# Two conditioned layers: gated matrix attention, latent attention, and convolutional feed-forward blocks

A Trainium2 kernel in Tile, and a series of changes to it. Each change is traced through the code, then its result is given.

The kernel streams weights from HBM through `Stream`, whose rings assign each raw tile to a tag such as `raw`, `acc`, `ar` or `u`. ScalarE and VectorE split each fp32 weight into a high and a low float32r part, and `mm3` combines three TensorE products into one PSUM tile. `_split` loads raw tiles ahead of use, and for every group of four `v` weights `_sum` forms combinations on VectorE before they are split. Side work runs as Python generators that `tick` resumes between matmul groups: `bg` for activations, and `bg2` for the modulation vectors of `ada_all`, which reads the `bc` tiles in `acc` and the weight tiles in `ar`. Tile inserts the semaphores and gives slots to the tiles of one tag in the code's order of first writes, so the place where a generator is resumed decides which tile is ahead in line.

## The inputs

The reference program's inputs, by name, type and shape:

~~~text
x: float32 [1, 256, 1024]
c: float32 [1, 1024]
ctx: float32 [1, 256, 1024]
c_ctx: float32 [1024]
ada_w: float32 [2, 1024, 6144]
ada_b: float32 [2, 6144]
ln_g: float32 [2, 2, 1024]
ln_b: float32 [2, 2, 1024]
ffn_w_in: float32 [2, 1024, 5632]
ffn_conv_w: float32 [2, 3, 2816]
ffn_conv_b: float32 [2, 2816]
ffn_w_out: float32 [2, 2816, 1024]
m_w_up: float32 [1, 1024, 2048]
m_conv_w: float32 [1, 3, 2048]
m_conv_b: float32 [1, 2048]
m_w_qk: float32 [1, 2048, 2048]
m_w_v: float32 [1, 2048, 2048]
m_w_gates: float32 [1, 2, 2048, 8]
m_b_gates: float32 [1, 2, 8]
m_w_og: float32 [1, 1024, 2048]
m_norm_g: float32 [1, 2048]
m_w_out: float32 [1, 2048, 1024]
a_w_dq: float32 [1, 1024, 384]
a_q_norm: float32 [1, 384]
a_w_uq: float32 [1, 384, 1536]
a_w_dkv: float32 [1, 1024, 320]
a_kv_norm: float32 [1, 256]
a_w_ukv: float32 [1, 256, 2048]
a_w_out: float32 [1, 1024, 1024]
g_w_qk: float32 [0, 1024, 1024]
g_w_v: float32 [0, 1024, 1024]
g_w_r: float32 [0, 1024, 1024]
g_w_a1: float32 [0, 2, 1024, 16]
g_w_a2: float32 [0, 2, 16, 512]
g_b_a: float32 [0, 2, 512]
g_norm_g: float32 [0, 1024]
g_w_out: float32 [0, 1024, 1024]
~~~

## The kernel

This version passes the check below. Parts that the changes do not touch are left out, as marked.

~~~python
import numpy as np
from contextlib import ExitStack
import concourse.bass as bass
import concourse.tile as tile
from concourse import mybir
F32 = mybir.dt.float32
F32R = mybir.dt.float32r
I32 = mybir.dt.int32
AF = mybir.ActivationFunctionType
ALU = mybir.AluOpType
AX = mybir.AxisListType
D = 1024
SEQ = 256
CTX = 256
T = SEQ + CTX
DEPTH = 2
GRID_W = 64
EPS = 1e-6
ALPHA = float((2 * DEPTH) ** 0.25)
F = 2816
NF = F // 128
H0 = 4
H1 = 8
DN, DR, DV = 128, 64, 128
ROPE_BASE = 10000.0
NEG = -1e30
CW = 1024
NB, NRAW, NU, NAR, NS = 3, 3, 31, 3, 15
SUMS = 5
AHEAD = 8
QA, QB, QC = 2, 4, 6
PA, PB, PC = 0, 2, 4
VE = {1: (3, 0), 2: (3, 0), 3: (3, 0)}
ADA_T, ADA_Q, ADA_M, ADA_F = 1.25, 1.5, 0.5, 1.2
NUP = 5
GROUPS = ((0, 2), (2, 4), (4, 6), (6, 8))
LOADS = [(c[0], int(c[1])) for c in "a0 r0 r1 x0 r2 a1 r3 r4 x1 a2 x2 x3 a3".split()]
STEPS = [(c[0], int(c[1])) for c in (
    "S0 W0 A0 D3 T0 D6 M0 W1 W2 S1 00 01 W3 W4 A1 03 T1 M1 02 04 10 11 S2 A2 12 T2 M2 13 14 21 "
    "S3 20 A3 24 T3 22 23 M3 31 32 33 34 30").split()]
TAIL = {"mout": 4, "fout0": 6, "aout": 7, "fout1": 6}
WIDE = {"mout": 5, "fout0": 6, "aout": 7, "fout1": 10}
def _stat(w, m, kt0, nkt):
    k = w.shape[0] // 128
    a = w.reshape(k, 128, w.shape[1])[kt0:kt0 + nkt, :, m * 128:(m + 1) * 128]
    return a.transpose(1, 0, 2).reshape(128, nkt * 128)
def _mov(w, kt0, nkt):
    k = w.shape[0] // 128
    return w.reshape(k, 128, w.shape[1])[kt0:kt0 + nkt].transpose(1, 0, 2).reshape(128, -1)
def _plan():
    ids, order = {}, []
    def add(key, cols, wide=False):
        if key not in ids:
            ids[key] = (len(ids), cols)
        order.append((key, wide))
    for m in range(16):
# ... lines 57 to 60 left out
    for p in range(2):
        for j in range(4):
            for n in ("vt2", "v11", "vt3", "vt1"):
                add((n, p, j), 1024)
        for j in range(4):
# ... lines 66 to 102 left out
def _pack(i):
# ... lines 104 to 115 left out
    for key, (n, cols) in ids.items():
# ... lines 117 to 149 left out
        ws[n, :, :cols] = b
    def col(a):
        a = np.asarray(a)
        k = a.shape[-1] // 128
        a = a.reshape(a.shape[:-1] + (k, 128))
        return np.moveaxis(a, -1, 0).reshape(128, -1)
# ... lines 156 to 177 left out
    cl = np.tile(np.arange(GRID_W, dtype=np.float32), rows)
# ... lines 179 to 184 left out
    rope = np.stack([np.tile(cc, (1, H1)), np.tile(ss, (1, H1))], 0).astype(np.float32)
    tok = np.concatenate([i["ctx"][0], i["x"][0]], 0)
    tokT = np.ascontiguousarray(tok.T.reshape(8, 128, T))
    arrays = {
        "ws": ws, "sm": np.ascontiguousarray(sm), "rope": np.ascontiguousarray(rope),
        "tok": np.ascontiguousarray(tok), "tokT": tokT,
        "ada_w": np.ascontiguousarray(i["ada_w"]),
        "adaT": np.ascontiguousarray(i["ada_w"].transpose(0, 2, 1)).reshape(2, 6, 8, 128, D),
        "crow": np.stack([i["c"][0], i["c_ctx"]]),
        "ln_g": np.ascontiguousarray(i["ln_g"]).reshape(4, D),
# ... lines 195 to 197 left out
class Stream:
    def __init__(self, k, ids, order, ws):
        self.k, self.ids, self.order, self.ws = k, ids, order, ws
        self.n = len(order)
        self.nl = self.ns = self.nu = 0
        self.live, self.kept = [], []
        self.limit = self.n
        self.raw, self.hl, self.tags = {}, {}, {}
        self.nsum = 0
        keys = [x[0] for x in order]
        self.bufs = [(0, [("raw", NRAW)] * NRAW)]
        self.bufs.append((keys.index(("vt2", 0, 0)), [("acc", 2)] * 2 + [("ar", NAR)] * NAR + [("u", NU)] * 3 + self.bufs[0][1]))
        self.bufs.append((keys.index(("gates", 0, 0)), self.bufs[0][1]))
        self.bufs.append((keys.index(("fout0", 0, 0)), self.bufs[-1][1] + [("acc", 2)] * 2))
        self.bufs.append((keys.index(("aout", 0, 0)), self.bufs[-1][1] + [("ar", NAR)] * NAR))
    def ring(self, j):
        return [x for x in self.bufs if x[0] <= j][-1]
    def skip(self, n):
        self.nl = self.ns = self.nu = n
    def _room(self):
        if self.nl >= self.n:
            return False
        j0, ring = self.ring(self.nl)
        tag = ring[(self.nl - j0) % len(ring)][0]
        return [self.tags[j] for j in self.raw].count(tag) < [x[0] for x in ring].count(tag)
    def _load(self):
# ... lines 224 to 226 left out
        j0, ring = self.ring(j)
        tag, bufs = ring[(j - j0) % len(ring)]
        t = k.pool.tile([128, CW], F32, tag=tag, name="raw", bufs=bufs)
        if key[0] == "vt4":
            k.nc.sync.dma_start(t, k.t2d[key[1]][key[2]])
            k.nc.gpsimd.dma_start(t, self.ws[n], accum_op=ALU.add)
        elif key[0] != "vt2":
            k.nc.sync.dma_start(t[:, :cols], self.ws[n, :, :cols])
        self.raw[j] = t
        self.tags[j] = tag
        self.nl += 1
    def _sum(self, j):
        key = self.order[j][0]
        if key[0] == "vt1":
            nc = self.k.nc
            t2, b11, b22, b12 = [self.raw[i] for i in range(j - 3, j + 1)]
            nc.vector.tensor_add(b22, b22, b12)
            nc.vector.tensor_add(t2, b22, b11)
            nc.vector.tensor_add(b12, b12, b11)
    def _split(self):
        k, j = self.k, self.ns
        key, wide = self.order[j]
        cols = self.ids[key][1]
        while self.nl <= j:
            self._load()
        self.nsum = max(self.nsum, j)
        while self.nsum < min(j + SUMS, self.n):
            while self.nl <= self.nsum:
                self._load()
            self._sum(self.nsum)
            self.nsum += 1
        raw = self.raw.pop(j)
        if wide:
            h, l = [k.pool.tile([128, CW], F32R, tag="u", name="wu", bufs=NU) for _ in range(2)]
        else:
            w = k.pool.tile([128, 2, CW], F32R, tag="w", name="w", bufs=NB)
            h, l = w[:, 0], w[:, 1]
            self.live.append(j)
        src = raw[:, :cols]
        if key[0] == "gates":
            v = h[:, 0:512].rearrange("p (k x n) -> p k x n", x=2, n=16)
            src = src.rearrange("p (k n) -> p k n", n=16)
            k.nc.scalar.copy(v[:, :, 0], src)
            k.nc.vector.tensor_sub(v[:, :, 1], src, v[:, :, 0])
        else:
            k.nc.scalar.copy(h[:, :cols], src)
            if key[0] == "vt2":
                k.nc.scalar.dma_start(k.t2d[key[1]][key[2]], src)
            k.nc.vector.tensor_sub(l[:, :cols], src, h[:, :cols])
        self.hl[j] = (h, l)
        self.ns += 1
        while self._room():
            self._load()
# ... lines 280 to 291 left out
    def pump(self, limit):
        self.limit = min(limit, self.n)
        while self.ns < self.limit and (self.order[self.ns][1] or len(self.live) < NB):
            self._split()
    def unhold(self, key=None):
        self.kept = [i for i in self.kept if key is not None and self.order[i][0][0] != key]
class K:
    def __init__(self, tc, es, off, a):
        self.tc, self.nc, self.off, self.a = tc, tc.nc, off, a
        self.pool = es.enter_context(tc.tile_pool(name="sb", bufs=1))
        self.psp = es.enter_context(tc.tile_pool(name="ps", bufs=8, space=bass.MemoryType.PSUM))
        self.dr = es.enter_context(tc.tile_pool(name="dr", bufs=1, space=bass.MemoryType.DRAM))
        self.bg, self.bg2, self.acc2, self.late = [], [], 0, []
    def u(self, name="u", dt=F32R):
        return self.pool.tile([128, 2, 512], dt, tag="u", name=name, bufs=NU)
    def uf(self, name="uf"):
        return self.pool.tile([128, 1024], F32, tag="u", name=name, bufs=NU)
    def s2(self, name="s2"):
        return self.pool.tile([128, 512], F32, tag="s2", name=name, bufs=NS)
    def hf(self, name="hf"):
        return self.pool.tile([128, 2, 256], F32R, tag="s2", name=name, bufs=NS)
    def ps(self, name="ps"):
        return self.psp.tile([128, 512], F32, tag="ps", name=name)
    def tiny(self, n, name):
        return self.pool.tile([128, n], F32, tag="tiny%d" % n, name=name, bufs=6 if n < 8 else 4 if n < 16 else 2)
    def mm3(self, out, w, x, start, stop):
        mm = self.nc.tensor.matmul
        mm(out, w[0], x[0], start=start, stop=False)
        mm(out, w[0], x[1], start=False, stop=False)
        mm(out, w[1], x[0], start=False, stop=stop)
    def split(self, hi, lo, src):
        self.nc.scalar.copy(hi, src)
        self.nc.vector.tensor_sub(lo, src, hi)
    def smc(self, name):
        o, n = self.off[name]
        return self.sm[:, o:o + n]
    def step(self, q):
        if q:
            try:
                next(q[0])
            except StopIteration:
                q.pop(0)
    def tick(self, n=1, n2=0):
        for _ in range(n):
            self.step(self.bg)
        self.acc2 += n2
        while self.acc2 >= 1:
            self.step(self.bg2)
            self.acc2 -= 1
    def take_late(self):
        self.bg, self.late = self.bg + self.late, []
    def drain(self):
        while self.bg:
            self.step(self.bg)
    def setup(self):
        nc, p = self.nc, self.pool
        a = self.a
        self.sm = p.tile([128, a["sm"].shape[1]], F32, name="sm")
        nc.sync.dma_start(self.sm, a["sm"])
        b1 = self.smc("ada_b")[:, 8:16]
        nc.vector.tensor_scalar(b1, b1, 1.0, None, op0=ALU.add)
        jp = p.tile([128, 128], I32, tag="s2", name="jp", bufs=NS)
        nc.gpsimd.iota(jp, pattern=[[1, 128]], base=0, channel_multiplier=-1)
        self.ident = p.tile([128, 128], F32, name="ident")
        nc.vector.tensor_scalar(self.ident, jp, 0.0, None, op0=ALU.is_equal)
        self.mask = p.tile([128, 2, 128], F32, name="mask")
        nc.vector.tensor_scalar(self.mask[:, 0], jp, 0.0, NEG, op0=ALU.is_gt, op1=ALU.mult)
        nc.vector.tensor_scalar(self.mask[:, 1], jp, 0.0, NEG, op0=ALU.is_lt, op1=ALU.mult)
        self.k1 = p.tile([128, 1], F32, name="k1")
        nc.vector.memset(self.k1, 1.0)
        self.zero = p.tile([128, 512], F32R, tag="s2", name="zero", bufs=NS)
        nc.vector.memset(self.zero.bitcast(F32), 0.0)
        self.keps = p.tile([128, 1], F32, name="keps")
        nc.vector.memset(self.keps, EPS)
        self.cond = p.tile([128, 8, 2], F32, name="cond")
        nc.scalar.activation(self.cond.rearrange("p a b -> p (a b)"), self.smc("cond"), AF.Silu)
        self.condr = p.tile([128, 8, 4], F32R, name="condr")
        self.split(self.condr[:, :, 0:2], self.condr[:, :, 2:4], self.cond)
        self.mod0 = p.tile([128, 2, 8, 2], F32, name="mod0")
        self.modc = {(0, c): self.mod0[:, c] for c in range(2)}
        self.gd = {}
        self.adav = p.tile([128, 32], F32, name="adav")
        nc.vector.memset(self.adav, 0.0)
        for l in range(2):
            for c in (3, 4) if l == 0 else (0, 1, 3, 4):
                self.modc[l, c] = p.tile([128, 8, 2], F32, name="mod%d%d" % (l, c))
            for c in (2, 5):
                self.gd[l, c] = self.dr.tile([2, D], F32, name="gd%d%d" % (l, c))
    def ada_split(self, g):
        r = []
        for w in self.adaw.pop(g):
            hi, lo = [self.pool.tile([128, 1024], F32R, tag="u", name="adas", bufs=NU) for _ in range(2)]
            self.split(hi, lo, w)
            r.append((hi, lo))
        return r
    def ada_rows(self, g, parts):
# ... lines 388 to 392 left out
        for i, (hi, lo) in enumerate(parts):
            for kk in range(1024 // n):
                k = i * (1024 // n) + kk
                c = slice(kk * n, (kk + 1) * n)
                for x in (hi, lo):
                    nc.tensor.matmul(pr[0:4, :n], self.condr[:, k, :], x[:, c], start=k == 0 and x is hi,
                                     stop=k == 7 and x is lo)
        r = self.s2("adarow")
        nc.scalar.copy(r[0:4, :n], pr[0:4, :n])
        return r
    def ada_T(self, g, r):
        nf = GROUPS[g][1] - GROUPS[g][0]
        pt = self.ps("adat")
        for i in range(2 * nf):
            self.nc.tensor.transpose(pt[:, 4 * i:4 * i + 4], r[0:4, i * 128:(i + 1) * 128], self.ident[0:4, 0:4])
        return pt
# ... lines 409 to 417 left out
    def ada_bg(self, l, c, nconds):
        nc = self.nc
        if c in (2, 5):
            v = self.adav
            col = v[:, 0:8 * nconds].rearrange("p (j k) -> p k j", k=8)
        else:
            col = self.modc[l, c][:, :, 0:nconds]
        for k in range(8):
            w = self.pool.tile([128, 1024], F32, tag="ar", name="ar", bufs=NAR)
            self.pace(w)
            nc.sync.dma_start(w, self.a["adaT"][l, c, k])
            for j in range(nconds):
                if j:
                    yield
                o = self.pool.tile([128, 1024], F32, tag="junk", name="junk", bufs=1) if j + 1 < nconds else w
                nc.vector.scalar_tensor_tensor(o, w, 1.0, self.bc[j], op0=ALU.mult, op1=ALU.mult,
                                               accum_out=col[:, k, j:j + 1])
            yield
        b = self.smc("ada_c")[:, 48 * l + 8 * c:48 * l + 8 * c + 8].unsqueeze(2).to_broadcast([128, 8, nconds])
        nc.vector.scalar_tensor_tensor(col, col, 1.0 if c in (1, 4) else 0.0, b, op0=ALU.add, op1=ALU.add)
        if c in (2, 5):
            t = self.pool.tile([128, 32], F32, tag="adat", name="adat", bufs=1)
            nc.vector.transpose(t, v)
            for q in range(4):
                nc.sync.dma_start(self.gd[l, c].rearrange("j (k q i) -> q (j k) i", q=4, i=32)[q, 0:8 * nconds],
                                  t[32 * q:32 * q + 8 * nconds])
    def pace(self, t):
        k = self.pool.tile([1, 1], F32, tag="tok", name="tok", bufs=6)
        self.nc.scalar.copy(k, self.st.last[0:1, 0:1].bitcast(F32))
        self.nc.gpsimd.tensor_copy(t[0:1, 0:1], k)
    def ada_all(self, items):
        nc = self.nc
        self.bc = []
        for j in range(2):
            r = self.pool.tile([128, 1024], F32, tag="acc", name="bc", bufs=2)
            self.pace(r)
            nc.sync.dma_start(r, self.a["crow"][j:j + 1, :].to_broadcast([128, 1024]))
            nc.scalar.activation(r, r, AF.Silu)
            self.bc.append(r)
        for l, c in items:
            yield from self.ada_bg(l, c, 2 if l == 0 or c < 2 else 1)
        self.bc = None
    def mod_tiles(self, ks):
        nc = self.nc
        sh, sc = self.modc[0, 0], self.modc[0, 1]
# ... lines 463 to 476 left out
    def h_split(self, k):
        h = self.u("hT")
        self.split(h[:, 0, :], h[:, 1, :], self.xT[k])
        self.hT.append(h)
    def start_up(self):
        nc, st = self.nc, self.st
        self.hT = []
        self.xcd = self.dr.tile([16, 128, 512], F32, name="xcd")
        self.xmd = self.dr.tile([16, 128, 512], F32, name="xmd")
        self.t2d = [[self.dr.tile([128, 1024], F32, name="t2d%d%d" % (p, j)) for j in range(4)] for p in range(2)]
        self.xA, self.x1, self.xc = {}, {}, []
        w, ps, raws = [], [], []
        src = self.a["ada_w"][0]
        self.adaw, self.xT = {}, []
        for op, g in LOADS:
            f0, f1 = GROUPS[g] if op != "r" else (0, 0)
            if op == "a":
# ... lines 494 to 496 left out
                for k in range(8):
                    if k % nk == 0:
                        t = self.uf("adaw")
                        self.adaw[g].append(t)
                    ap = bass.AP(tensor=src.tensor, offset=src.offset + k * 128 * 6 * D + f0 * 128,
                                 ap=[[6 * D, 128], [D, 2], [1, wd]])
                    c = k % nk * 2 * wd
                    nc.sync.dma_start(t[:, c:c + 2 * wd].rearrange("p (a b) -> p a b", a=2), ap)
            elif op == "x":
                for i in range(f0, f1):
                    x = self.s2("xT")
                    nc.sync.dma_start(x, self.a["tokT"][i])
                    self.xT.append(x)
            else:
                n, _ = st.ids["up", g, 0]
                r = self.pool.tile([128, 1024], F32, tag="raw" if g < 3 else "ar", name="raw0",
                                   bufs=NRAW if g < 3 else NAR)
                nc.sync.dma_start(r, st.ws[n])
                raws.append(r)
        def wsplit(m):
            if m < 3:
                t = self.pool.tile([128, 2, CW], F32R, tag="w", name="w", bufs=NB)
                h, l = t[:, 0], t[:, 1]
            elif m == 3:
                h, l = [self.pool.tile([128, CW], F32R, tag="acc", name="w0", bufs=2) for _ in range(2)]
            else:
                h, l = [self.pool.tile([128, CW], F32R, tag="u", name="w0", bufs=NU) for _ in range(2)]
            self.split(h, l, raws[m])
            w.append((h, l))
            ps.append(self.ps("up"))
# ... lines 527 to 555 left out
    def conv(self, ps, w3, b, tmp, n):
        nc = self.nc
        nseg = n // 256
        nc.scalar.activation(tmp[:, :n], ps[:, :n], AF.Identity, bias=b, scale=w3[1])
        t3 = tmp[:, :n].rearrange("p (s t) -> p s t", s=nseg)
        p3 = ps[:, :n].rearrange("p (s t) -> p s t", s=nseg)
        nc.vector.scalar_tensor_tensor(t3[:, :, 1:256], p3[:, :, 0:255], w3[0], t3[:, :, 1:256],
                                       op0=ALU.mult, op1=ALU.add)
        nc.vector.scalar_tensor_tensor(t3[:, :, 0:255], p3[:, :, 1:256], w3[2], t3[:, :, 0:255],
                                       op0=ALU.mult, op1=ALU.add)
        nc.scalar.activation(tmp[:, :n], tmp[:, :n], AF.Silu)
    def up_evac(self, m, ps):
        mcw, mcb = self.smc("mcw"), self.smc("mcb")
        raw = self.s2("xr")
        self.nc.scalar.copy(raw, ps)
        j = m // 2
        if m % 2:
            xm = self.u("xm")
            self.split(xm[:, 0], xm[:, 1], ps)
            self.xA[2, j], self.xA[3, j] = xm[:, :, 0:256], xm[:, :, 256:512]
        else:
            self.x1[j] = xm = self.u("x1")
            self.split(xm[:, 0, 0:256], xm[:, 1, 0:256], ps[:, 0:256])
            self.xA[1, j] = xm[:, :, 0:256]
        self.nc.gpsimd.dma_start(self.xmd[m], raw)
        tmp = self.s2("cv")
        self.conv(ps, [mcw[:, j * 16 + m:j * 16 + m + 1] for j in range(3)], mcb[:, m:m + 1], tmp, 512)
        self.nc.gpsimd.dma_start(self.xcd[m], tmp)
    def w_up(self):
        st = self.st
        for m in range(NUP, 16):
            w = st.use(("up", m, 0))
            ps = self.ps("up")
            for k in range(8):
                c = slice(k * 128, (k + 1) * 128)
                self.mm3(ps, (w[0][:, c], w[1][:, c]), (self.hT[k][:, 0], self.hT[k][:, 1]), k == 0, k == 7)
            self.up_evac(m, ps)
    def xc_load(self, k):
        x = self.s2("xcr")
        self.nc.gpsimd.dma_start(x, self.xcd[k])
        u = self.u("xc")
        self.split(u[:, 0], u[:, 1], x)
        self.xc.append(u)
    def tokmm(self, key, s, x, evac, each=None):
        st = self.st
        nk = len(x)
        pss = [self.ps("tok") for _ in range(4)]
        for c in range(nk // 2):
            w = st.use((key, s, c))
            for kk in range(2):
                k = 2 * c + kk
                for t in range(4):
                    ts = slice(t * 128, (t + 1) * 128)
                    cs = slice(kk * 512, (kk + 1) * 512)
                    self.mm3(pss[t], (x[k][:, 0, ts], x[k][:, 1, ts]), (w[0][:, cs], w[1][:, cs]),
                             k == 0, k == nk - 1)
            self.tick(1, ADA_T)
            if each is not None:
                each(s, c)
        for t in range(4):
            evac(s, t, pss[t])
    def w_og(self):
        self.od = self.dr.tile([H0, 4, 128, 512], F32, name="od")
        def evac(s, t, ps):
            o = self.s2("o")
            self.nc.scalar.activation(o, ps, AF.Sigmoid)
            self.nc.scalar.dma_start(self.od[s, t], o)
        for s in range(4):
            self.tokmm("og", s, self.hT, evac)
        self.hT = None
    def x_sums(self):
        nc = self.nc
        a, b = slice(0, 256), slice(256, 512)
        r = {}
        def load(j):
            r[j] = [self.s2("xs1"), self.s2("xs2")]
            for i in range(2):
                nc.gpsimd.dma_start(r[j][i], self.xmd[2 * j + i])
        load(0)
        load(1)
        yield
        for j in range(8):
            x1, x2 = r.pop(j)
            nc.vector.tensor_sub(x2[:, b], x1[:, b], x2[:, b])
            nc.vector.tensor_sub(x1[:, b], x1[:, a], x1[:, b])
            nc.vector.tensor_sub(x1[:, a], x2[:, b], x1[:, a])
            nc.vector.tensor_add(x2[:, a], x2[:, a], x1[:, a])
            yield
            if j < 6:
                load(j + 2)
            u = self.u("s23")
            self.split(u[:, 0], u[:, 1], x1)
            self.xA["S2", j], self.xA["S3", j] = u[:, :, a], u[:, :, b]
            u = self.x1.pop(j)
            self.split(u[:, 0, b], u[:, 1, b], x2[:, b])
            self.xA["S1", j] = u[:, :, b]
            if j % 2 == 0:
                u4 = self.u("s4")
            c = (a, b)[j % 2]
            self.split(u4[:, 0, c], u4[:, 1, c], x2[:, a])
            self.xA["S4", j] = u4[:, :, c]
            yield
    def w_v(self):
        nc, st, A = self.nc, self.st, self.xA
        self.vd = self.dr.tile([H0, 4, 128, 512], F32, name="vd")
        def prod(ps, a, w, h, j):
            for b in range(2):
                ts = slice(b * 128, (b + 1) * 128)
                cs = slice(h * 512, (h + 1) * 512)
                self.mm3(ps[b], (a[:, 0, ts], a[:, 1, ts]), (w[0][:, cs], w[1][:, cs]), j == 0, j == 7)
        def pair(name):
            return [self.ps(name) for _ in range(2)]
        def put(s, t, v):
            nc.gpsimd.dma_start(self.vd[s, t], v)
        for p in range(2):
            p6, p1, p7, p5 = [pair("tok") for _ in range(4)]
            for i in range(4):
                for name, ps, x in (("vt2", p6, "S2"), ("v11", p1, 1), ("vt3", p7, "S3"), ("vt1", p5, "S1")):
                    w = st.use((name, p, i))
                    for h in range(2):
                        prod(ps, A[x, 2 * i + h], w, h, 2 * i + h)
                    self.tick(1)
                    if p == 1 and i and name in ("v11", "vt1"):
                        self.xc_load(len(self.xc))
            u1, u3, u4 = [], [], []
            for b in range(2):
                u = self.s2("u1")
                nc.scalar.copy(u, p1[b])
                u1.append(u)
                u = self.s2("u2")
# ... lines 686 to 691 left out
            for b in range(2):
# ... lines 693 to 695 left out
                put(2 * p + 1, 2 + b, v)
            p2, p4, p3 = pair("tok"), pair("tok"), pair("tok")
            for i in range(4):
                for name, ps, x in (("v21", p2, 2), ("vt4", p4, 3), ("v22", p3, "S4")):
                    w = st.use((name, p, i))
                    for h in range(2):
                        prod(ps, A[x, 2 * i + h], w, h, 2 * i + h)
                    self.tick(1)
                    if p == 1 and len(self.xc) < 16:
                        self.xc_load(len(self.xc))
            for b in range(2):
                nc.vector.tensor_tensor(u1[b], p2[b], u1[b], op=ALU.add)
                put(2 * p, b, u1[b])
            for b in range(2):
                nc.vector.tensor_tensor(u3[b], p4[b], u3[b], op=ALU.add)
                put(2 * p, 2 + b, u3[b])
            for b in range(2):
                nc.vector.tensor_tensor(u4[b], p3[b], u4[b], op=ALU.add)
                put(2 * p + 1, b, u4[b])
        self.xA = None
    def gates(self):
        gp = self.ps("gates")
        w = self.st.use(("gates", 0, 0))[0]
        for k in range(16):
            for x in range(2):
                self.nc.tensor.matmul(gp[0:32], w[:, k * 32:(k + 1) * 32], self.xc[k][:, x],
                                      start=k == 0 and x == 0, stop=k == 15 and x == 1)
        return gp
    def gate_chain(self, gp):
# ... lines 725 to 727 left out
        R = slice(0, 64)
        sel = self.pool.tile([32, 128], F32R, tag="s2", name="sel", bufs=NS)
# ... lines 730 to 766 left out
        self.ad = self.dr.tile([2, 4, 512], F32, name="ad")
# ... lines 768 to 777 left out
        self.gcol = self.pool.tile([128, 2, 4, 64], F32, tag="s2", name="gcol", bufs=NS)
        nc.vector.tensor_copy(self.gcol.rearrange("p a b c -> p (a b c)"), pt)
        yield
    def w_qk(self, h, nt, early=None):
        self.qk = getattr(self, "qk", {})
        for j in range(4):
# ... lines 784 to 797 left out
    def s_mm(self, h):
# ... lines 799 to 814 left out
        S = []
# ... lines 816 to 820 left out
    def head(self, h, S, big=False):
# ... lines 822 to 832 left out
        P = []
        for g in range(3):
            jbs = [0, 1] if g == 0 else [g + 1]
            if big:
                w = self.uf("W")
                W = [w[:, 0:512], w[:, 512:1024]]
            else:
                W = [self.s2("W0"), self.s2("W1")]
# ... lines 841 to 870 left out
            R = self.tiny(4, "R")
# ... lines 872 to 912 left out
    def v_steps(self, h):
        nc = self.nc
        self.vh, self.oh = [], []
        for s in range(4):
            if s % 2 == 0:
                r = self.uf("vr")
            c = slice((s % 2) * 512, (s % 2 + 1) * 512)
            nc.gpsimd.dma_start(r[:, c], self.vd[h, s])
            u = self.u("v")
            self.split(u[:, 0], u[:, 1], r[:, c])
            self.vh.append(u)
            yield
        for s in range(4):
            if s % 2 == 0:
                o = self.uf("oh")
            c = slice((s % 2) * 512, (s % 2 + 1) * 512)
            nc.gpsimd.dma_start(o[:, c], self.od[h, s])
            self.oh.append(o[:, c])
            yield
    def av(self, h):
        nc = self.nc
        PT, v = self.PT, self.vh
        ts = []
        for t in range(4):
            ps = self.ps("av")
            if t < 2:
                blocks = [(PT[0], s, s) for s in range(2)]
            else:
                blocks = [(PT[1], s, s) for s in range(2)] + [(PT[2], s, s + 2) for s in range(2)]
            for n, (u, i, s) in enumerate(blocks):
                c = slice(i * 256 + (t % 2) * 128, i * 256 + (t % 2) * 128 + 128)
                self.mm3(ps, (u[:, 0, c], u[:, 1, c]), (v[s][:, 0], v[s][:, 1]), n == 0, n == len(blocks) - 1)
            ts.append(ps)
        for t in range(4):
            nc.vector.tensor_tensor(self.oh[t], ts[t], self.oh[t], op=ALU.mult)
        r = self.oh
        self.PT = self.vh = self.oh = None
        return r
    def post(self, h, tt):
        nc = self.nc
        ss = self.tiny(4, "ss")
        jk = self.s2("jk")
        for t in range(4):
            nc.scalar.activation(jk, tt[t], AF.Square, accum_out=ss[:, t:t + 1])
        nc.scalar.activation(ss, ss, AF.Sqrt, bias=self.keps, scale=1.0 / 512.0)
        nc.vector.reciprocal(ss, ss)
        for t in range(4):
            nc.vector.tensor_scalar(tt[t], tt[t], ss[:, t:t + 1], None, op0=ALU.mult)
        yield
        g = self.smc("mng")
        for e in range(4):
            pt = self.ps("hnT")
            for t in range(4):
                nc.tensor.transpose(pt[:, t * 128:(t + 1) * 128], tt[t][:, e * 128:(e + 1) * 128], self.ident)
            k = h * 4 + e
            u = self.u("hn")
            nc.scalar.activation(u[:, 0], pt, AF.Copy, scale=g[:, k:k + 1])
            nc.vector.scalar_tensor_tensor(u[:, 1], pt, g[:, k:k + 1], u[:, 0], op0=ALU.mult, op1=ALU.subtract)
            self.hn[k] = u
            if e % 2:
                yield
    def bcast(self, row, name):
        ts = []
        for h in range(2):
            t = self.s2(name)
            self.nc.gpsimd.dma_start(t, row[:, h * 512:(h + 1) * 512].to_broadcast([128, 512]))
            ts.append(t)
        return ts
    def ln_rows(self, pss, xres, gate, fin=None):
        nc = self.nc
        self.zs = zs = []
# ... lines 984 to 1024 left out
    def ln_mod_cols(self, ln, l, c, cond):
        nc = self.nc
        A = self.tiny(8, "lnA")
        B = self.tiny(8, "lnB")
# ... lines 1029 to 1060 left out
    def ln_x(self, ln, zs, dst):
# ... lines 1062 to 1065 left out
        for t in range(2):
            for h in range(2):
# ... lines 1068 to 1071 left out
                yield
    def outmm(self, key, ks, act, pss, toks, nk, nt, last=False, n2=0):
        def mms(k, w, t, ps, cs):
            hi, lo = act(k)
            ts = slice(toks + t * 128, toks + (t + 1) * 128)
            self.mm3(ps, (hi[:, ts], lo[:, ts]), (w[0][:, cs], w[1][:, cs]), k == 0, k == nk - 1)
        ks = list(ks)
        tail = ks[-TAIL[key]:] if last else []
        for k in ks[:len(ks) - len(tail)]:
            w = self.st.use((key, 0, k))
            for t in range(2):
                for ps, cs in pss[t]:
                    mms(k, w, t, ps, cs)
            self.tick(nt, n2)
        if tail:
            ws = [self.st.use((key, 0, k), hold=True) for k in tail]
            for t in range(2):
                for ps, cs in pss[t]:
                    for k, w in zip(tail, ws):
                        mms(k, w, t, ps, cs)
            self.st.unhold(key)
            self.tick(nt)
    def acc4(self, fine=False):
        r = []
        for t in range(2):
            cuts = (0, 512, 768, 1024) if fine and t else (0, 512, 1024)
            r.append([(self.ps("y")[:, 0:b - a], slice(a, b)) for a, b in zip(cuts, cuts[1:])])
        return r
    def res_load(self, src, t0):
        xs = []
        for t in range(2):
            hs = []
            for h in range(2):
                x = self.s2("xres")
                self.nc.gpsimd.dma_start(x, src[t0 + t][:, h * 512:(h + 1) * 512])
                hs.append(x)
            xs.append(hs)
        return xs
    def ffn_half(self, ps, w, hT, g):
        gs = slice(g * 256, (g + 1) * 256)
        for k in range(8):
            c = slice(k * 128, (k + 1) * 128)
            hi, lo = hT(k)
            self.mm3(ps[:, gs], (w[0][:, c], w[1][:, c]), (hi[:, gs], lo[:, gs]), k == 0, k == 7)
    def ffn_pre(self, l, hT):
        r = []
        for n in range(NB):
            w = self.st.use(("fin%d" % l, n // 2, n % 2), hold=True)
            ps = self.ps("fin")
# ... lines 1121 to 1123 left out
    def ffn_in(self, l, hT, n, nt, pre=()):
# ... lines 1125 to 1129 left out
        for p in range(NF):
            pss = []
            for j in range(2):
                if pre:
                    w, ps = pre.pop(0)
                    self.ffn_half(ps, w, hT, 1)
                    if not pre:
# ... lines 1137 to 1139 left out
                    ps = self.ps("fin")
                    for k in range(8):
                        c = slice(k * 128, (k + 1) * 128)
                        hi, lo = hT(k)
                        self.mm3(ps[:, :n], (w[0][:, c], w[1][:, c]), (hi, lo), k == 0, k == 7)
                pss.append(ps)
                self.tick(nt, ADA_F)
            tmp = self.s2("fg")
            self.conv(pss[0], [cw[:, j * NF + p:j * NF + p + 1] for j in range(3)], cb[:, p:p + 1], tmp, n)
            nc.vector.tensor_tensor(tmp[:, :n], tmp[:, :n], pss[1][:, :n], op=ALU.mult)
            a = self.u("act")
            nc.scalar.copy(a[:, 0, :n], tmp[:, :n])
            nc.vector.tensor_sub(a[:, 1, :n], tmp[:, :n], a[:, 0, :n])
            acts.append(a)
# ... lines 1154 to 1161 left out
    def rope_rows(self, out, src, t, n):
        nc = self.nc
        r = self.s2("rp")
        cc, ss = self.ropet[t]
        v = lambda ap: ap.rearrange("p (g two f) -> p g two f", two=2, f=16)
        nc.vector.tensor_tensor(v(r[:, :n]), v(src)[:, :, ::-1, :], v(ss[:, :n]), op=ALU.mult)
        nc.vector.tensor_tensor(out, src, cc[:, :n], op=ALU.mult)
# ... lines 1169 to 1211 left out
    def ukn(self, g):
        cs = slice(g * 256, (g + 1) * 256)
        for h in range(H1):
# ... lines 1215 to 1222 left out
            u = self.kn[h]
            self.split(u[:, 0, cs], u[:, 1, cs], ps[:, hs])
    def uv(self, g):
        for t in (2 * g, 2 * g + 1):
            ts = slice(t * 128, (t + 1) * 128)
            for h in range(2):
# ... lines 1229 to 1233 left out
                u = self.u("v1")
                self.split(u[:, 0], u[:, 1], ps)
                self.v1.append(u)
    def mla_ctx(self, hc):
        self.wd = [self.st.use(("dkv", 0, c), hold=True) for c in range(3)]
        self.ckT = [self.u("ckT0"), self.u("ckT1")]
        self.krT = self.u("krT")
        self.nc.vector.memset(self.krT[64:128, 1].bitcast(F32), 0.0)
        self.dkv_T(self.dkv_rows(self.dkv_mm(hc, self.wd), 0), 0)
    def rope_load(self):
        self.ropet = []
        for t in range(2):
            r = self.pool.tile([128, 2, 512], F32, tag="ar", name="rope", bufs=NAR)
            self.nc.sync.dma_start(r, self.a["rope"][:, t * 128:(t + 1) * 128, :].rearrange("a p f -> p a f"))
            self.ropet.append((r[:, 0], r[:, 1]))
    def mla_kv(self):
        st = self.st
        self.wk = [st.use(("ukn", 0, c)) for c in range(2)]
        self.wv = [st.use(("uv", 0, c)) for c in range(2)]
        self.kn = [self.u("kn") for _ in range(H1)]
        self.v1 = []
    def mla(self, hl):
        nc, st = self.nc, self.st
        st.limit = [x[0] for x in st.order].index(("aout", 0, 0))
        rows = self.dkv_rows(self.dkv_mm(hl, self.wd), 2)
        self.wd = None
        st.unhold("dkv")
        self.tick()
        pss = [self.ps("dq0"), self.ps("dq1")]
        for c in range(4):
            w = st.use(("dq", 0, c))
            self.tick()
            for kk in range(2):
                k = 2 * c + kk
# ... lines 1268 to 1306 left out
        for t in range(2):
            r = self.s2("qr")
            self.rope_rows(r, pss[t], t, 512)
            u = self.pool.tile([128, H1, 2, 64], F32R, tag="u", name="qrs", bufs=NU)
# ... lines 1311 to 1332 left out
        def rotary(i):
# ... lines 1334 to 1338 left out
            u = self.pool.tile([128, 512], F32R, tag="s2", name="qrT", bufs=NS)
# ... lines 1340 to 1342 left out
        def scores(h):
            Ps = []
            for t in range(2):
# ... lines 1346 to 1352 left out
                P = self.s2("P1")
# ... lines 1354 to 1359 left out
        def trans(h, Ps):
            PT = []
# ... lines 1362 to 1389 left out
        for h in range(H1 + 1):
            if 1 <= h < H1:
                st.pump(ao + h)
            if h >= 2:
                PTs[h - 2] = trans(h - 2, Ps.pop(h - 2))
            if h < H1:
                Ps[h] = scores(h)
            if h < 6 and h % 2 == 1:
                rotary(h // 2 + 1)
            if h < 2:
                queries(h + 2)
            if h >= 2:
                attend(h - 2, PTs.pop(h - 2))
        yield oT
        attend(H1 - 1, trans(H1 - 1, Ps.pop(H1 - 1)))
        st.limit = st.n
        self.krT = self.kn = self.v1 = None
        yield oT
def build(tc, off, a, out):
    es = ExitStack()
    with es:
        k = K(tc, es, off, a)
        nc = k.nc
        ids, order = _plan()
        k.st = st = Stream(k, ids, order, a["ws"])
        k.setup()
        st.skip(NUP)
        k.start_up()
        k.w_up()
        k.bg2.append(k.ada_all(((0, 2),)))
        k.bg = [k.x_sums()]
        k.w_og()
        while k.bg2:
            k.step(k.bg2)
        k.w_v()
        k.drain()
        k.bg2.append(k.ada_all(((0, 3), (0, 4), (0, 5), (1, 0), (1, 1), (1, 2), (1, 3), (1, 4), (1, 5))))
        gp = k.gates()
        S = None
        tt = None
        k.hn = {}
        for h in range(H0):
            gens = []
# ... lines 1433 to 1443 left out
            S = k.s_mm(h)
        k.xc = None
        hn = lambda i: (k.hn[i][:, 0], k.hn[i][:, 1])
        pc = k.acc4()
        k.bg = [k.head(3, S, True), k.post(2, tt)]
        vs = k.v_steps(3)
        for i in range(8):
            k.outmm("mout", range(i, i + 1), hn, pc, 0, 16, 2, n2=ADA_M)
            next(vs, None)
        k.drain()
        tt = k.av(3)
        k.bg = [k.post(3, tt)]
        k.outmm("mout", range(8, 12), hn, pc, 0, 16, 1, n2=ADA_M)
        k.drain()
        tokr = a["tok"].rearrange("(t p) d -> t p d", p=128)
        xr = k.res_load(tokr, 0)
        gate = k.bcast(k.gd[0, 2][1:2, :], "gate")
        k.outmm("mout", range(12, 16), hn, pc, 0, 16, 1, n2=ADA_M)
        x1d = k.dr.tile([4, 128, D], F32, name="x1d")
        gb = {}
        h0 = [k.u("h0") for _ in range(8)]
        def after0(pss, xr, gate, g, ln, l, c, dst, xdst):
            cond = 1 - g
            A, B = k.ln_mod_cols(ln, l, c, cond)
            yield from k.ln_rows(pss, xr, gate)
            zs = k.zs
            yield from k.ln_T(zs, A, B, dst, g == 1)
            if xdst is not None:
                k.late.append(k.ln_x(ln, zs, xdst))
        k.bg = [after0(pc, xr, gate, 0, 0, 0, 3, lambda i: (h0[i][:, 0, 0:256], h0[i][:, 1, 0:256]),
                       [x1d[0], x1d[1]])]
        pl = k.acc4()
        xr = k.res_load(tokr, 2)
        gate = k.bcast(k.gd[0, 2][0:1, :], "gate")
        k.outmm("mout", range(16 - TAIL["mout"]), hn, pl, 256, 16, 1, n2=ADA_M)
        k.drain()
        k.outmm("mout", range(16 - TAIL["mout"], 16), hn, pl, 256, 16, 1, True)
        k.hn = {}
        h0f = lambda i: (h0[i][:, 0], h0[i][:, 1])
        pre = k.ffn_pre(0, h0f)
        k.bg = [after0(pl, xr, gate, 1, 0, 0, 3, lambda i: (h0[i][:, 0, 256:512], h0[i][:, 1, 256:512]),
                       [x1d[2], x1d[3]])]
        k.drain()
        k.take_late()
        acts = k.ffn_in(0, h0f, 512, 1, pre)
        k.drain()
        while k.bg2:
            k.step(k.bg2)
        h0 = None
        act = lambda i: (acts[i][:, 0], acts[i][:, 1])
        pc = k.acc4()
        xr = k.res_load(x1d, 0)
        gate = k.bcast(k.gd[0, 5][1:2, :], "gate")
        k.outmm("fout0", range(NF), act, pc, 0, NF, 1)
        hcu = [k.u("hc") for _ in range(4)]
        hc = lambda i: tuple(hcu[i // 2][:, n, (i % 2) * 256:(i % 2 + 1) * 256] for n in range(2))
        k.bg = [after0(pc, xr, gate, 0, 1, 1, 0, hc, None)]
        pl = k.acc4()
        xr = k.res_load(x1d, 2)
        gate = k.bcast(k.gd[0, 5][0:1, :], "gate")
        k.outmm("fout0", range(NF - TAIL["fout0"]), act, pl, 256, NF, 1)
        k.drain()
        kv0 = [x[0] for x in order].index(("ukn", 0, 0))
        st.limit = kv0 + PA
        k.rope_load()
# ... lines 1509 to 1514 left out
        x2d = k.dr.tile([2, 128, D], F32, name="x2d")
# ... lines 1516 to 1543 left out
        x3d = k.dr.tile([2, 128, D], F32, name="x3d")
# ... lines 1545 to 1566 left out
def kernel(**inputs):
# ... lines 1568 to 1573 left out
    for n, v in arrays.items():
        feeds["in_" + n] = v
        aps[n] = nc.dram_tensor("in_" + n, v.shape, mybir.dt.from_np(v.dtype), kind="ExternalInput").ap()
    out = nc.dram_tensor("out_0_dram", (SEQ, D), F32, kind="ExternalOutput").ap()
# ... lines 1578 to 1582 left out
~~~

## The check

Each version is built for the chip and then run in the instruction-level simulator with its race detector on. The run must end, and the outputs must be finite and agree with the reference within bounds. A version can fail by a data race (a PSUM bank conflict among them), a semaphore race, a deadlock, NaN or inf, wrong values, a read of memory that it has not written, or a refusal by the build. The simulator fills memory that was never written with NaN and refuses most reads of bytes that still belong to an earlier tile. Tile gives a tile its slot at its first write; tiles of one tag take their slots in the order in which the code first writes them, while other ready work may be reordered; a deadlock over slots is found when the kernel is built.

## Change 1, to the kernel above

~~~diff
--- before.py
+++ after.py
@@ -25,13 +25,13 @@
 ROPE_BASE = 10000.0
 NEG = -1e30
 CW = 1024
-NB, NRAW, NU, NAR, NS = 3, 3, 31, 3, 15
+NB, NRAW, NU, NS = 3, 3, 31, 15
 SUMS = 5
 AHEAD = 8
 QA, QB, QC = 2, 4, 6
 PA, PB, PC = 0, 2, 4
 VE = {1: (3, 0), 2: (3, 0), 3: (3, 0)}
-ADA_T, ADA_Q, ADA_M, ADA_F = 1.25, 1.5, 0.5, 1.2
+ADA_T, ADA_Q, ADA_M, ADA_F = 1.25, 1.6, 0.6, 1.3
 NUP = 5
 GROUPS = ((0, 2), (2, 4), (4, 6), (6, 8))
 LOADS = [(c[0], int(c[1])) for c in "a0 r0 r1 x0 r2 a1 r3 r4 x1 a2 x2 x3 a3".split()]
@@ -206,10 +206,10 @@
         self.nsum = 0
         keys = [x[0] for x in order]
         self.bufs = [(0, [("raw", NRAW)] * NRAW)]
-        self.bufs.append((keys.index(("vt2", 0, 0)), [("acc", 2)] * 2 + [("ar", NAR)] * NAR + [("u", NU)] * 3 + self.bufs[0][1]))
+        self.bufs.append((keys.index(("vt2", 0, 0)), [("acc", 2)] * 2 + [("ar", 2), ("ar", 2), ("ar1", 1)] + [("u", NU)] * 3 + self.bufs[0][1]))
         self.bufs.append((keys.index(("gates", 0, 0)), self.bufs[0][1]))
-        self.bufs.append((keys.index(("fout0", 0, 0)), self.bufs[-1][1] + [("acc", 2)] * 2))
-        self.bufs.append((keys.index(("aout", 0, 0)), self.bufs[-1][1] + [("ar", NAR)] * NAR))
+        self.bufs.append((keys.index(("fout0", 0, 8)), self.bufs[-1][1] + [("acc", 2)] * 2 + [("ar1", 1), ("junk", 1)]))
+        self.bufs.append((keys.index(("aout", 0, 0)), self.bufs[-1][1] + [("ar", 2)] * 2))
     def ring(self, j):
         return [x for x in self.bufs if x[0] <= j][-1]
     def skip(self, n):
@@ -423,16 +423,14 @@
         else:
             col = self.modc[l, c][:, :, 0:nconds]
         for k in range(8):
-            w = self.pool.tile([128, 1024], F32, tag="ar", name="ar", bufs=NAR)
-            self.pace(w)
-            nc.sync.dma_start(w, self.a["adaT"][l, c, k])
+            w = self.art.pop(0)
+            self.ar_load()
             for j in range(nconds):
-                if j:
-                    yield
-                o = self.pool.tile([128, 1024], F32, tag="junk", name="junk", bufs=1) if j + 1 < nconds else w
+                o = self.pool.tile([128, 1024], F32, tag="junk", name="junk", bufs=1)
+                self.gate(col[0:1, k, j:j + 1])
                 nc.vector.scalar_tensor_tensor(o, w, 1.0, self.bc[j], op0=ALU.mult, op1=ALU.mult,
                                                accum_out=col[:, k, j:j + 1])
-            yield
+                yield
         b = self.smc("ada_c")[:, 48 * l + 8 * c:48 * l + 8 * c + 8].unsqueeze(2).to_broadcast([128, 8, nconds])
         nc.vector.scalar_tensor_tensor(col, col, 1.0 if c in (1, 4) else 0.0, b, op0=ALU.add, op1=ALU.add)
         if c in (2, 5):
@@ -441,19 +439,32 @@
             for q in range(4):
                 nc.sync.dma_start(self.gd[l, c].rearrange("j (k q i) -> q (j k) i", q=4, i=32)[q, 0:8 * nconds],
                                   t[32 * q:32 * q + 8 * nconds])
-    def pace(self, t):
-        k = self.pool.tile([1, 1], F32, tag="tok", name="tok", bufs=6)
-        self.nc.scalar.copy(k, self.st.last[0:1, 0:1].bitcast(F32))
-        self.nc.gpsimd.tensor_copy(t[0:1, 0:1], k)
+    def gate(self, ap):
+        self.nc.scalar.copy(ap, self.st.last[0:1, 0:1].bitcast(F32))
+    def ar_load(self):
+        if self.arq:
+            l, c, k = self.arq.pop(0)
+            w = self.pool.tile([128, 1024], F32, tag=("ar", "ar", "ar1")[self.nar % 3], name="ar", bufs=(2, 2, 1)[self.nar % 3])
+            self.nar += 1
+            self.nc.sync.dma_start(w, self.a["adaT"][l, c, k])
+            self.art.append(w)
     def ada_all(self, items):
         nc = self.nc
         self.bc = []
         for j in range(2):
             r = self.pool.tile([128, 1024], F32, tag="acc", name="bc", bufs=2)
-            self.pace(r)
+            self.gate(r[0:1, 0:1])
             nc.sync.dma_start(r, self.a["crow"][j:j + 1, :].to_broadcast([128, 1024]))
+            self.bc.append(r)
+        self.arq = [(l, c, k) for l, c in items for k in range(8)]
+        self.art, self.nar = [], 0
+        for _ in range(2):
+            self.ar_load()
+        for _ in range(2):
+            yield
+        for r in self.bc:
             nc.scalar.activation(r, r, AF.Silu)
-            self.bc.append(r)
+        yield
         for l, c in items:
             yield from self.ada_bg(l, c, 2 if l == 0 or c < 2 else 1)
         self.bc = None
@@ -510,7 +521,7 @@
             else:
                 n, _ = st.ids["up", g, 0]
                 r = self.pool.tile([128, 1024], F32, tag="raw" if g < 3 else "ar", name="raw0",
-                                   bufs=NRAW if g < 3 else NAR)
+                                   bufs=NRAW if g < 3 else 2)
                 nc.sync.dma_start(r, st.ws[n])
                 raws.append(r)
         def wsplit(m):
@@ -592,7 +603,8 @@
             self.up_evac(m, ps)
     def xc_load(self, k):
         x = self.s2("xcr")
-        self.nc.gpsimd.dma_start(x, self.xcd[k])
+        self.gate(x[0:1, 0:1])
+        self.nc.scalar.dma_start(x, self.xcd[k])
         u = self.u("xc")
         self.split(u[:, 0], u[:, 1], x)
         self.xc.append(u)
@@ -1143,7 +1155,7 @@
                         hi, lo = hT(k)
                         self.mm3(ps[:, :n], (w[0][:, c], w[1][:, c]), (hi, lo), k == 0, k == 7)
                 pss.append(ps)
-                self.tick(nt, ADA_F)
+                self.tick(nt, ADA_F if p else 0)
             tmp = self.s2("fg")
             self.conv(pss[0], [cw[:, j * NF + p:j * NF + p + 1] for j in range(3)], cb[:, p:p + 1], tmp, n)
             nc.vector.tensor_tensor(tmp[:, :n], tmp[:, :n], pss[1][:, :n], op=ALU.mult)
@@ -1243,7 +1255,7 @@
     def rope_load(self):
         self.ropet = []
         for t in range(2):
-            r = self.pool.tile([128, 2, 512], F32, tag="ar", name="rope", bufs=NAR)
+            r = self.pool.tile([128, 2, 512], F32, tag="ar", name="rope", bufs=2)
             self.nc.sync.dma_start(r, self.a["rope"][:, t * 128:(t + 1) * 128, :].rearrange("a p f -> p a f"))
             self.ropet.append((r[:, 0], r[:, 1]))
     def mla_kv(self):
@@ -1475,7 +1487,8 @@
         pl = k.acc4()
         xr = k.res_load(tokr, 2)
         gate = k.bcast(k.gd[0, 2][0:1, :], "gate")
-        k.outmm("mout", range(16 - TAIL["mout"]), hn, pl, 256, 16, 1, n2=ADA_M)
+        k.outmm("mout", range(6), hn, pl, 256, 16, 1, n2=ADA_M)
+        k.outmm("mout", range(6, 16 - TAIL["mout"]), hn, pl, 256, 16, 1)
         k.drain()
         k.outmm("mout", range(16 - TAIL["mout"], 16), hn, pl, 256, 16, 1, True)
         k.hn = {}
~~~

The change prefetches the `adaT` tiles, splits tag `ar` into `ar` and `ar1`, replaces `pace` with `gate`, moves `xc_load` to the scalar queue and retunes the `ADA_*` rates. Two things are to be checked: whether the first `ada_all` finishes with `bc`, `ar` and `ar1` before the `vt2` ring's loads need those slots, and whether the second is finished before the `("fout0", 0, 8)` ring takes `acc`, `ar1` and `junk`.

`w_og` calls `self.tick(1, ADA_T)` sixteen times at 1.25, which resumes the first `ada_all` twenty times. Resumptions 1 to 3 prepare `bc`; 4 to 19 run the sixteen products of `ada_bg`, index k starting at resumption 4 + 2k. `ar_load` runs two tiles ahead, so the k = 7 tile is requested at resumption 14. There `self.nar % 3` is 1, tag `ar`.

Splitting `og` weight 11, counted from 0, forces loads through weight 15 by `SUMS`. `_room` then sees no raw in `acc` or `ar` and loads into the `vt2` ring. That split stands before tick 12, behind no more than thirteen resumptions. So `v11` into `acc`, and `vt3` and `vt1` into `ar`, are written ahead of the k = 7 load, and perhaps of the k = 6 load, also `ar`, at resumption 12.

`v11` waits for `acc`, both slots held by `bc` until the k = 7 products. Those wait for their `ar` tile, both slots held by `vt3` and `vt1`. `tensor_add(t2, b22, b11)` and `tensor_add(b12, b12, b11)` hold these until `v11`, which is `b11`, arrives. The circle closes long before the `fout0` ring matters.

Verdict: it deadlocks.

Result: the version deadlocked.

~~~text
DeadlockException: Deadlock detected!
Tile raw_1506 (needed by I-1507, InstDMACopy from kernel.py::234) is waiting for a slot of tag 'acc' of pool 'sb' (bufs=2); all of that tag's slots are held by bc_1130, bc_1133.
Tile ar_1547 (needed by I-1548, InstDMACopy from kernel.py::449) is waiting for a slot of tag 'ar' (without tag= or offset=, a tile's tag is its name) of pool 'sb' (bufs=2); all of that tag's slots are held by raw_1508, raw_1510.
Tile raw_1884 (needed by I-1885, InstDMACopy from kernel.py::234) is waiting for a slot of tag 'ar1' of pool 'sb' (bufs=1); all of that tag's slots are held by raw_1512.
[cut]
~~~

## Change 2, to the kernel above

~~~diff
--- before.py
+++ after.py
@@ -25,13 +25,13 @@
 ROPE_BASE = 10000.0
 NEG = -1e30
 CW = 1024
-NB, NRAW, NU, NAR, NS = 3, 3, 31, 3, 15
+NB, NRAW, NU, NS = 3, 3, 31, 15
 SUMS = 5
 AHEAD = 8
 QA, QB, QC = 2, 4, 6
 PA, PB, PC = 0, 2, 4
 VE = {1: (3, 0), 2: (3, 0), 3: (3, 0)}
-ADA_T, ADA_Q, ADA_M, ADA_F = 1.25, 1.5, 0.5, 1.2
+ADA_T, ADA_Q, ADA_M, ADA_F = 1.75, 1.6, 0.6, 1.3
 NUP = 5
 GROUPS = ((0, 2), (2, 4), (4, 6), (6, 8))
 LOADS = [(c[0], int(c[1])) for c in "a0 r0 r1 x0 r2 a1 r3 r4 x1 a2 x2 x3 a3".split()]
@@ -206,10 +206,10 @@
         self.nsum = 0
         keys = [x[0] for x in order]
         self.bufs = [(0, [("raw", NRAW)] * NRAW)]
-        self.bufs.append((keys.index(("vt2", 0, 0)), [("acc", 2)] * 2 + [("ar", NAR)] * NAR + [("u", NU)] * 3 + self.bufs[0][1]))
+        self.bufs.append((keys.index(("vt2", 0, 0)), [("acc", 2)] * 2 + [("ar", 2), ("ar", 2), ("ar1", 1)] + [("u", NU)] * 3 + self.bufs[0][1]))
         self.bufs.append((keys.index(("gates", 0, 0)), self.bufs[0][1]))
-        self.bufs.append((keys.index(("fout0", 0, 0)), self.bufs[-1][1] + [("acc", 2)] * 2))
-        self.bufs.append((keys.index(("aout", 0, 0)), self.bufs[-1][1] + [("ar", NAR)] * NAR))
+        self.bufs.append((keys.index(("fout0", 0, 8)), self.bufs[-1][1] + [("acc", 2)] * 2 + [("ar1", 1), ("junk", 1)]))
+        self.bufs.append((keys.index(("aout", 0, 0)), self.bufs[-1][1] + [("ar", 2)] * 2))
     def ring(self, j):
         return [x for x in self.bufs if x[0] <= j][-1]
     def skip(self, n):
@@ -423,16 +423,14 @@
         else:
             col = self.modc[l, c][:, :, 0:nconds]
         for k in range(8):
-            w = self.pool.tile([128, 1024], F32, tag="ar", name="ar", bufs=NAR)
-            self.pace(w)
-            nc.sync.dma_start(w, self.a["adaT"][l, c, k])
+            w = self.art.pop(0)
+            self.ar_load()
             for j in range(nconds):
-                if j:
-                    yield
-                o = self.pool.tile([128, 1024], F32, tag="junk", name="junk", bufs=1) if j + 1 < nconds else w
+                o = self.pool.tile([128, 1024], F32, tag="junk", name="junk", bufs=1)
+                self.gate(col[0:1, k, j:j + 1])
                 nc.vector.scalar_tensor_tensor(o, w, 1.0, self.bc[j], op0=ALU.mult, op1=ALU.mult,
                                                accum_out=col[:, k, j:j + 1])
-            yield
+                yield
         b = self.smc("ada_c")[:, 48 * l + 8 * c:48 * l + 8 * c + 8].unsqueeze(2).to_broadcast([128, 8, nconds])
         nc.vector.scalar_tensor_tensor(col, col, 1.0 if c in (1, 4) else 0.0, b, op0=ALU.add, op1=ALU.add)
         if c in (2, 5):
@@ -441,19 +439,32 @@
             for q in range(4):
                 nc.sync.dma_start(self.gd[l, c].rearrange("j (k q i) -> q (j k) i", q=4, i=32)[q, 0:8 * nconds],
                                   t[32 * q:32 * q + 8 * nconds])
-    def pace(self, t):
-        k = self.pool.tile([1, 1], F32, tag="tok", name="tok", bufs=6)
-        self.nc.scalar.copy(k, self.st.last[0:1, 0:1].bitcast(F32))
-        self.nc.gpsimd.tensor_copy(t[0:1, 0:1], k)
+    def gate(self, ap):
+        self.nc.scalar.copy(ap, self.st.last[0:1, 0:1].bitcast(F32))
+    def ar_load(self):
+        if self.arq:
+            l, c, k = self.arq.pop(0)
+            w = self.pool.tile([128, 1024], F32, tag=("ar", "ar", "ar1")[self.nar % 3], name="ar", bufs=(2, 2, 1)[self.nar % 3])
+            self.nar += 1
+            self.nc.sync.dma_start(w, self.a["adaT"][l, c, k])
+            self.art.append(w)
     def ada_all(self, items):
         nc = self.nc
         self.bc = []
         for j in range(2):
             r = self.pool.tile([128, 1024], F32, tag="acc", name="bc", bufs=2)
-            self.pace(r)
+            self.gate(r[0:1, 0:1])
             nc.sync.dma_start(r, self.a["crow"][j:j + 1, :].to_broadcast([128, 1024]))
+            self.bc.append(r)
+        self.arq = [(l, c, k) for l, c in items for k in range(8)]
+        self.art, self.nar = [], 0
+        for _ in range(2):
+            self.ar_load()
+        for _ in range(2):
+            yield
+        for r in self.bc:
             nc.scalar.activation(r, r, AF.Silu)
-            self.bc.append(r)
+        yield
         for l, c in items:
             yield from self.ada_bg(l, c, 2 if l == 0 or c < 2 else 1)
         self.bc = None
@@ -510,7 +521,7 @@
             else:
                 n, _ = st.ids["up", g, 0]
                 r = self.pool.tile([128, 1024], F32, tag="raw" if g < 3 else "ar", name="raw0",
-                                   bufs=NRAW if g < 3 else NAR)
+                                   bufs=NRAW if g < 3 else 2)
                 nc.sync.dma_start(r, st.ws[n])
                 raws.append(r)
         def wsplit(m):
@@ -592,7 +603,8 @@
             self.up_evac(m, ps)
     def xc_load(self, k):
         x = self.s2("xcr")
-        self.nc.gpsimd.dma_start(x, self.xcd[k])
+        self.gate(x[0:1, 0:1])
+        self.nc.scalar.dma_start(x, self.xcd[k])
         u = self.u("xc")
         self.split(u[:, 0], u[:, 1], x)
         self.xc.append(u)
@@ -1143,7 +1155,7 @@
                         hi, lo = hT(k)
                         self.mm3(ps[:, :n], (w[0][:, c], w[1][:, c]), (hi, lo), k == 0, k == 7)
                 pss.append(ps)
-                self.tick(nt, ADA_F)
+                self.tick(nt, ADA_F if p else 0)
             tmp = self.s2("fg")
             self.conv(pss[0], [cw[:, j * NF + p:j * NF + p + 1] for j in range(3)], cb[:, p:p + 1], tmp, n)
             nc.vector.tensor_tensor(tmp[:, :n], tmp[:, :n], pss[1][:, :n], op=ALU.mult)
@@ -1243,7 +1255,7 @@
     def rope_load(self):
         self.ropet = []
         for t in range(2):
-            r = self.pool.tile([128, 2, 512], F32, tag="ar", name="rope", bufs=NAR)
+            r = self.pool.tile([128, 2, 512], F32, tag="ar", name="rope", bufs=2)
             self.nc.sync.dma_start(r, self.a["rope"][:, t * 128:(t + 1) * 128, :].rearrange("a p f -> p a f"))
             self.ropet.append((r[:, 0], r[:, 1]))
     def mla_kv(self):
@@ -1475,7 +1487,8 @@
         pl = k.acc4()
         xr = k.res_load(tokr, 2)
         gate = k.bcast(k.gd[0, 2][0:1, :], "gate")
-        k.outmm("mout", range(16 - TAIL["mout"]), hn, pl, 256, 16, 1, n2=ADA_M)
+        k.outmm("mout", range(6), hn, pl, 256, 16, 1, n2=ADA_M)
+        k.outmm("mout", range(6, 16 - TAIL["mout"]), hn, pl, 256, 16, 1)
         k.drain()
         k.outmm("mout", range(16 - TAIL["mout"], 16), hn, pl, 256, 16, 1, True)
         k.hn = {}
~~~

The change prefetches `adaT` tiles through `ar_load`, splits `ar` into `ar` and `ar1`, replaces `pace` with `gate`, and sets `ADA_T` to 1.75 among other rates. Two things are to be checked: whether the second `ada_all` is finished with `acc`, `ar1` and `junk` before the `("fout0", 0, 8)` ring claims them, and whether the first takes its last step on `bc` before the `vt2` ring loads into `acc`.

The ring starting at `("fout0", 0, 8)` opens with three `raw` entries, so `acc` serves weights 11 and 12, `ar1` 13 and `junk` 14. `_split` loads four weights ahead, and after it `_room` refuses more `raw`, so the first `acc` load follows the split of `fout0` 6. `use` keeps at most `NB` = 3 narrow weights live, which puts that split behind the first `fout0` uses. Those stand after `while k.bg2:`, which runs the second `ada_all` to its end.

In `w_og` sixteen ticks at 1.75 give 28 resumptions. The products fill 4 to 19, and the last `ar_load`, for k = 7, is in resumption 14. The `vt2` ring's loads start after the split of `og` weight 11, counted from 0. With three live weights, `og` 8 must have been fetched: at least eight ticks, so at least 14 resumptions. Every `ar` and `ar1` request is therefore ahead of the raws. Resumptions 15 to 19 need no new slot but `junk`, and end at tick 11, with no `v` weight yet split for `gate` to read. `bc` is freed.

Verdict: it passes the check.

Result: the version passed the check.

## Change 3, on top of change 2

~~~diff
--- before.py
+++ after.py
@@ -31,7 +31,7 @@
 QA, QB, QC = 2, 4, 6
 PA, PB, PC = 0, 2, 4
 VE = {1: (3, 0), 2: (3, 0), 3: (3, 0)}
-ADA_T, ADA_Q, ADA_M, ADA_F = 1.75, 1.6, 0.6, 1.3
+ADA_T, ADA_Q, ADA_M, ADA_F = 1.25, 1.6, 0.6, 1.3
 NUP = 5
 GROUPS = ((0, 2), (2, 4), (4, 6), (6, 8))
 LOADS = [(c[0], int(c[1])) for c in "a0 r0 r1 x0 r2 a1 r3 r4 x1 a2 x2 x3 a3".split()]
@@ -460,7 +460,7 @@
         self.art, self.nar = [], 0
         for _ in range(2):
             self.ar_load()
-        for _ in range(2):
+        for _ in range(3):
             yield
         for r in self.bc:
             nc.scalar.activation(r, r, AF.Silu)
~~~

The change lowers `ADA_T` from 1.75 to 1.25 and makes `ada_all` yield three times instead of two before its `Silu` activations. Two things are to be checked: whether the sixteen ticks of `w_og` carry the first `ada_all` past its last use of `bc` before the `vt2` ring loads into `acc`, and whether the second `ada_all` still ends before the `("fout0", 0, 8)` ring claims `acc`, `ar1` and `junk`.

At 1.25 the sixteen ticks of `w_og` give twenty resumptions. Three yields and the `Silu` resumption come first, so products fill 5 to 20, with index k starting at 5 + 2k. The k = 7 tile is requested by the k = 5 pass, at resumption 15, which needs tick 12. Its `self.nar` is 7, so its tag is `ar`.

Splitting `og` weight 11, counted from 0, loads through weight 15, and `_room` goes straight on into the `vt2` ring, because it counts only the stream's own raws. This stands before the use of `og` 11, so behind eleven ticks or fewer and thirteen resumptions or fewer. The DMA of `v11` into `acc`, then `vt3` and `vt1` into `ar`, precede the k = 7 request, and perhaps the k = 6 request, also `ar`, at resumption 13.

Both `acc` slots stay with `bc` until the k = 7 products, and these lack their `ar` tile. Both `ar` slots go to `vt3` and `vt1`. `_sum` reads each of them together with `b11`, the `v11` tile, so neither is released before `v11` has its `acc` slot. Nobody can move, and the `fout0` ring plays no part.

Verdict: it deadlocks.

Result: the version deadlocked.

~~~text
DeadlockException: Deadlock detected!
Tile raw_1503 (needed by I-1504, InstDMACopy from kernel.py::234) is waiting for a slot of tag 'acc' of pool 'sb' (bufs=2); all of that tag's slots are held by bc_1130, bc_1133.
Tile ar_1586 (needed by I-1587, InstDMACopy from kernel.py::449) is waiting for a slot of tag 'ar' (without tag= or offset=, a tile's tag is its name) of pool 'sb' (bufs=2); all of that tag's slots are held by raw_1505, raw_1507.
Tile raw_1884 (needed by I-1885, InstDMACopy from kernel.py::234) is waiting for a slot of tag 'ar1' of pool 'sb' (bufs=1); all of that tag's slots are held by raw_1509.
[cut]
~~~

## Change 4, on top of change 2

~~~diff
--- before.py
+++ after.py
@@ -631,7 +631,7 @@
         def evac(s, t, ps):
             o = self.s2("o")
             self.nc.scalar.activation(o, ps, AF.Sigmoid)
-            self.nc.scalar.dma_start(self.od[s, t], o)
+            self.nc.gpsimd.dma_start(self.od[s, t], o)
         for s in range(4):
             self.tokmm("og", s, self.hT, evac)
         self.hT = None
@@ -644,7 +644,6 @@
             for i in range(2):
                 nc.gpsimd.dma_start(r[j][i], self.xmd[2 * j + i])
         load(0)
-        load(1)
         yield
         for j in range(8):
             x1, x2 = r.pop(j)
@@ -653,8 +652,8 @@
             nc.vector.tensor_sub(x1[:, a], x2[:, b], x1[:, a])
             nc.vector.tensor_add(x2[:, a], x2[:, a], x1[:, a])
             yield
-            if j < 6:
-                load(j + 2)
+            if j < 7:
+                load(j + 1)
             u = self.u("s23")
             self.split(u[:, 0], u[:, 1], x1)
             self.xA["S2", j], self.xA["S3", j] = u[:, :, a], u[:, :, b]
~~~

The change moves the `od` stores in `w_og` from the scalar queue to the gpsimd queue and makes `x_sums` load one pair ahead instead of two. Two things are to be checked: whether no gpsimd load in `x_sums` waits for an `s2` slot whose release needs an `od` store queued behind it, and whether `r[j]` is loaded before each `r.pop(j)` and `xA` filled before `w_v` reads it.

In `w_og`, `evac` writes tile `o`, applies the sigmoid and stores it to `od` on the next line. A `load` of `x_sums` runs from a `tick`, which stands before or after a whole group of four evacuations. Tiles of tag `s2` take slots in order of first write, so an `o` that holds a slot while a load waits was written earlier. Its store is also earlier in the code, and needs only that `o`. An `o` written later cannot hold a slot before the load. No circle exists, and demand falls: `x_sums` keeps two pairs, four tiles, where the version it starts from keeps three; `NS` is 15.

`load(0)` precedes the first yield. Pass j then calls `load(j + 1)` for j = 0 to 6, so pairs 1 to 7 are each present before their `r.pop(j)`. `x_sums` fills `xA` for pair j at resumption 3 + 2j. Sixteen `w_og` ticks cover pairs 0 to 6; pair 7 needs resumption 17, the first tick of `w_v`. `w_v` first reads pair 7 at i = 3, after twelve ticks. The sums are unchanged.

Verdict: it passes the check.

Result: the version passed the check.
